# A change to a kernel

A Trainium2 kernel in Tile. Each change is traced through the code before it is run; then its result is given, and at the end why.

## The inputs

From the reference program:

~~~python
D_MODEL = 1024
BATCH = 1
SEQ = 1024
DEPTH = 1
ATT_GROUPS = ((128, 1), (512, 4), (2048, 16))
ATT_HEADS_PER_GROUP = 8
ATT_HEAD_DIM = 64
N_ATT_HEADS = len(ATT_GROUPS) * ATT_HEADS_PER_GROUP
ATT_QKV = N_ATT_HEADS * ATT_HEAD_DIM
ATT_WIDTH = ATT_HEADS_PER_GROUP * ATT_HEAD_DIM
ALIBI_MAX_EXP = 8.0
NEG_INF = -1e30
HGRN_EXPAND = 128
HGRN_HEADS = D_MODEL // HGRN_EXPAND
HGRN_KEY = HGRN_EXPAND
HGRN_VAL = D_MODEL // HGRN_HEADS
HGRN_FDIM = HGRN_HEADS * HGRN_KEY
HGRN_WIDTH = HGRN_HEADS * HGRN_VAL
HGRN_CHUNK = 64
D_FF = ((8 * D_MODEL + 3 * 256 - 1) // (3 * 256)) * 256
DEEPNORM_ALPHA = (2.0 * DEPTH) ** 0.25
DEEPNORM_BETA = (8.0 * DEPTH) ** -0.25
LN_EPS = 1e-5
RMS_EPS = 1e-6
IN_SPLITS = (ATT_QKV, ATT_QKV, ATT_QKV,
             HGRN_FDIM, HGRN_FDIM, HGRN_FDIM,
             HGRN_WIDTH, HGRN_WIDTH,
             D_MODEL, D_MODEL)
IN_COL_SCALE = (1.0, 1.0, DEEPNORM_BETA, 1.0, 1.0, 1.0, DEEPNORM_BETA, 1.0, 1.0, 1.0)
def setup_inputs(seed: int = 0) -> dict:
    key = jax.random.key(seed)
    ks = jax.random.split(key, 20)
    f32 = jnp.float32
    def nrm(k, shape, scale):
        return jax.random.normal(k, shape, f32) * scale
    x = nrm(ks[0], (BATCH, SEQ, D_MODEL), 1.0)
    ln_in_g = 1.0 + nrm(ks[1], (D_MODEL,), 0.02)
    ln_in_b = nrm(ks[2], (D_MODEL,), 0.02)
    piece_keys = jax.random.split(ks[3], len(IN_SPLITS))
    w_in = jnp.concatenate(
        [nrm(pk, (DEPTH, D_MODEL, c), (D_MODEL ** -0.5) * sc)
         for pk, c, sc in zip(piece_keys, IN_SPLITS, IN_COL_SCALE)], axis=-1)
    hgrn_lb = nrm(ks[4], (2, DEPTH + 1, HGRN_FDIM), 0.1)
    hgrn_norm_g = 1.0 + nrm(ks[5], (DEPTH, HGRN_VAL), 0.02)
    w_att_up = nrm(ks[6], (DEPTH, ATT_WIDTH, D_MODEL), ATT_WIDTH ** -0.5)
    w_hgrn_up = nrm(ks[7], (DEPTH, HGRN_WIDTH, D_MODEL), HGRN_WIDTH ** -0.5)
    w_o = nrm(ks[8], (DEPTH, D_MODEL, D_MODEL), (D_MODEL ** -0.5) * DEEPNORM_BETA)
    ln1_g = 1.0 + nrm(ks[9], (DEPTH, D_MODEL), 0.02)
    ln1_b = nrm(ks[10], (DEPTH, D_MODEL), 0.02)
    w_ffn_in = nrm(ks[11], (DEPTH, D_MODEL, 2 * D_FF), (D_MODEL ** -0.5) * DEEPNORM_BETA)
    w_ffn_out = nrm(ks[12], (DEPTH, D_FF, D_MODEL), (D_FF ** -0.5) * DEEPNORM_BETA)
    ln2_g = 1.0 + nrm(ks[13], (DEPTH, D_MODEL), 0.02)
    ln2_b = nrm(ks[14], (DEPTH, D_MODEL), 0.02)
    return {"x": x, "ln_in_g": ln_in_g, "ln_in_b": ln_in_b, "w_in": w_in,
            "hgrn_lb": hgrn_lb, "hgrn_norm_g": hgrn_norm_g,
            "w_att_up": w_att_up, "w_hgrn_up": w_hgrn_up, "w_o": w_o,
            "ln1_g": ln1_g, "ln1_b": ln1_b, "w_ffn_in": w_ffn_in, "w_ffn_out": w_ffn_out,
            "ln2_g": ln2_g, "ln2_b": ln2_b}
def setup_inputs(seed=0):
    import zlib
    import numpy as np
    out = dict(_drawn_inputs(seed))
    spreads = {}
    factors = {'hgrn_lb': 8.0,
     'hgrn_norm_g': 23.431,
     'ln1_g': 7.75,
     'ln1_b': 7.914,
     'ln2_g': 20.715,
     'ln2_b': 21.707,
     'w_att_up': 4.952}
    for name, (base, spread) in spreads.items():
        noise = np.random.default_rng([zlib.crc32(name.encode()), seed]).standard_normal(out[name].shape)
        drawn = base * np.exp(spread * noise) if base else spread * noise
        out[name] = __import__('jax').numpy.asarray(drawn.astype(out[name].dtype))
    for name, factor in factors.items():
        out[name] = (out[name] * factor).astype(out[name].dtype)
    return out
~~~

## The kernel

This version passes the check below. Parts that the changes do not touch are left out, as marked.

~~~python
import math
from contextlib import ExitStack
import numpy as np
import concourse.bass as bass
import concourse.tile as tile
from concourse import mybir
from concourse._compat import with_exitstack
F32 = mybir.dt.float32
F32R = mybir.dt.float32r
I32 = mybir.dt.int32
AF = mybir.ActivationFunctionType
OP = mybir.AluOpType
AX = mybir.AxisListType
PSUM = bass.MemoryType.PSUM
DRAM = bass.MemoryType.DRAM
D = 1024
T = 1024
KT = D // 128
HALF = 512
# ... lines 20 to 23 left out
LN_EPS = 1e-5
# ... lines 25 to 32 left out
def make_tables():
    p = np.arange(128)
    ident = np.eye(128, dtype=np.float32)
    parts = [ident]
    for tau in range(4):
        t = np.zeros((128, 128), np.float32)
        src = 32 * ((p // 4) % 4) + (8 * tau - 4 + p // 16) % 32
        t[src, p] = 1.0
        parts.append(t)
    i, u = p // 32, p % 32
    m = np.zeros((128, 8, 4, 2), np.float32)
    for tt in range(8):
        tok = (128 * tt - 64 + p) % T
        m[p, tt, tok % 4, tok // 512] = 1.0
    parts.append(m.reshape(128, 64))
    c = np.arange(256)
    rel = 64 + p[:, None] - c[None]
    parts.append(np.where(np.abs(rel) <= 64, -np.abs(rel), NEG).astype(np.float32))
    c = np.arange(192)
    for h in range(2):
        s = 128 * h + 4 * u + i
        rel = s[:, None] - (c[None] + 64 * h)
        parts.append(np.where(np.abs(rel) <= 64, -4 * np.abs(rel), NEG).astype(np.float32))
    c = np.arange(128)
    for h in range(2):
        e, il = i // 2, i % 2
        rel = 32 * h + u[:, None] - (c % 64)[None]
        same = il[:, None] == (c // 64)[None]
        parts.append(np.where(same, -16 * np.abs(rel), NEG).astype(np.float32))
    half = p // 64
# ... lines 63 to 69 stand in the diff
    evac_ahead = 1000
    def __init__(self, ctx, tc, x, ln_in_g, ln_in_b, w_in, hgrn_lb, hgrn_norm_g, w_att_up, w_hgrn_up,
                 w_o, ln1_g, ln1_b, w_ffn_in, w_ffn_out, ln2_g, ln2_b, tabs, out, dbg=None):
        self.tc, self.nc, self.ctx = tc, tc.nc, ctx
        self.x = x[0]
        self.ln = {"in": (ln_in_g, ln_in_b), "1": (ln1_g[0], ln1_b[0]), "2": (ln2_g[0], ln2_b[0])}
        self.w_in, self.lbw, self.ng = w_in[0], hgrn_lb, hgrn_norm_g[0]
        self.wa, self.wr, self.wo = w_att_up[0], w_hgrn_up[0], w_o[0]
        self.wfi, self.wfo, self.tabs, self.out = w_ffn_in[0], w_ffn_out[0], tabs, out[0]
# ... lines 79 to 83 left out
        self.cst = ctx.enter_context(tc.tile_pool(name="cst", bufs=1))
        self.tiny = ctx.enter_context(tc.tile_pool(name="tiny", bufs=1))
        self.pad(self.cst, CST_PAD)
        self.wpool = self.pool("wp", "right")
        self.wp = self.wpool.__enter__()
        dram = ctx.enter_context(tc.tile_pool(name="dram", bufs=1, space=DRAM))
        def scratch(name, n):
            if name in self.dbg:
                return [self.dbg[name][i] for i in range(n)]
            return [dram.tile([128, 1024], F32, name=f"{name}{i}") for i in range(n)]
# ... lines 94 to 100 stand in the diff
                     for h in range(8)]
        self.at_d = [{(k, g): dram.tile([128, T], F32, name=f"at{j}{k}{g}") for k in "qkv" for g in range(3)}
                     for j in range(4)]
        self.td = [dram.tile([128, 4, HALF], F32, name=f"td{i}") for i in range(3)]
        self.gd = {p: dram.tile([128, NF // 2, HALF], F32, name=f"gd{p}") for p in range(1, 8)}
        self.consts()
    def pad(self, pool, n):
        if n:
            self.nc.gpsimd.memset(pool.tile([128, n // 4], F32, name=f"pad{n}"), 0.0)
    def ps_pj(self, i=None):
        if i is None:
            self.npj += 1
            i = self.npj
        return self.psum.tile([128, HALF], F32, tag=f"pj{i % 4}", name="pj", bufs=1)
    def ps_sd(self):
        return self.psum.tile([128, HALF], F32, tag="sd", name="sd", bufs=4)
    def consts(self):
        nc, cst = self.nc, self.cst
        tb = cst.tile([128, 384], F32, name="tabs_sb")
        nc.scalar.dma_start(tb[:, 0:128], self.tabs[:, 0:128])
        def rest():
            nc.scalar.dma_start(tb[:, 128:192], self.tabs[:, 640:704])
            nc.scalar.dma_start(tb[:, 192:384], self.tabs[:, 1600:TABW])
        self.rest = rest
        o = 0
        def take(n):
            nonlocal o
            v = tb[:, o:o + n]
            o += n
            return v
        self.ident = take(128)
# ... lines 132 to 155 stand in the diff
        return t
    def stats(self, pool, y, tag):
        nc = self.nc
        st = self.tiny.tile([128, 2, 6], F32, name=f"bn{tag}", tag="bnst", bufs=3)
        for j in range(2):
            nc.vector.bn_stats(st[:, j, :], y[:, HALF * j:HALF * (j + 1)])
        mv = self.tiny.tile([128, 4], F32, name=f"mv{tag}", tag="bnmv", bufs=3)
        self.rstd(mv, st)
        return mv
    def rstd(self, mv, st):
        nc = self.nc
        nc.vector.bn_aggr(mv[:, 0:2], st)
        nc.vector.tensor_scalar(mv[:, 2:3], mv[:, 1:2], LN_EPS, None, op0=OP.add)
        nc.gpsimd.tensor_tensor(mv[:, 2:3], mv[:, 2:3], self.mhalf[:, 0:1], OP.pow)
    def split(self, hi, lo, src, eng_hi="act", eng_lo="pool", key=None):
        nc = self.nc
        if eng_hi == "act":
            nc.scalar.copy(hi, src)
        else:
            nc.vector.tensor_copy(hi, src)
        e = nc.gpsimd if eng_lo == "pool" else nc.vector
        ins = e.tensor_sub(lo, src, hi.bitcast(F32))
        if key:
            self.ordered(key, ins)
    def ordered(self, key, ins):
        last = self.issued.get(key)
        if last is not None:
            self.tc.add_manual_dep(ins.ins, last, mybir.DependencyInfo(
                mybir.DependencyClass.NoSync, mybir.DependencyReason.DATA), reason=f"order of {key}")
        self.issued[key] = ins.ins.name
        return ins
    def queued(self, dst, src):
        self.ordered("loads", self.nc.sync.dma_start(dst, src))
# ... lines 189 to 191 left out
    def weights(self, w, r0, nk, c0, pool=None, bufs=2):
# ... lines 193 to 196 left out
        for k0 in range(0, nk, 4):
            hi, lo = self.granules(pool)
            self.split(hi, lo, raw[:, k0:k0 + 4, :])
            out += [(hi[:, k, :], lo[:, k, :]) for k in range(4)]
        return out
    def mm3(self, ps, whi, wlo, xhi, xlo, first, last, **kw):
        nc = self.nc
        nc.tensor.matmul(ps, whi, xhi, start=first, stop=False, **kw)
        nc.tensor.matmul(ps, whi, xlo, start=False, stop=False, **kw)
        nc.tensor.matmul(ps, wlo, xhi, start=False, stop=last, **kw)
    def project(self, w, nk, c0, xhi, xlo, evac):
        self.project_many([(w, nk, c0, evac, self.weights(w, 0, nk, c0))], xhi, xlo)
    def project_many(self, jobs, xhi, xlo):
        for h in range(2):
            s = slice(HALF * h, HALF * (h + 1))
            for _, nk, _, evac, ws in jobs:
                ps = self.ps_pj()
                for k, (hi, lo) in enumerate(ws):
                    self.mm3(ps, hi, lo, xhi[:, k, s], xlo[:, k, s], k == 0, k == nk - 1)
                with self.tc.high_priority(offset=self.evac_ahead):
                    evac(h, ps)
    def normalise(self, pool, y, x, mv):
        nc = self.nc
        nc.vector.scalar_tensor_tensor(mv[:, 3:4], mv[:, 0:1], -1.0, mv[:, 2:3], op0=OP.mult, op1=OP.mult)
        nc.scalar.activation(y, x, AF.Identity, bias=mv[:, 3:4], scale=mv[:, 2:3])
    def transposed(self, pool, n, q, g, b, v=None, bufs=2, on_act=(1, 3, 6)):
        nc = self.nc
        ps = self.ps_sd()
        for k in range(4):
            nc.tensor.transpose(ps[:, 128 * k:128 * (k + 1)], n[:, 128 * (4 * q + k):128 * (4 * q + k + 1)],
                                self.ident)
        if v is None:
            v = pool.tile([128, 4, 128], F32, name="tsv", tag="tsv", bufs=bufs)
        for k in range(4):
            kk = 4 * q + k
            p = ps[:, 128 * k:128 * (k + 1)]
            if kk in on_act:
                nc.scalar.activation(v[:, k, :], p, AF.Identity, bias=b[:, kk:kk + 1], scale=g[:, kk:kk + 1])
# ... lines 235 to 303 stand in the diff
            yield
    @staticmethod
    def order_src(ps, g, kind):
        if g == 0:
            return ps
        if g == 1 and kind != "q":
            return ps.rearrange("p (s r) -> p r s", r=4)
        return ps.rearrange("p (u i r) -> p r i u", i=4, r=4)
    @staticmethod
# ... lines 313 to 318 left out
    def plain(self, dst, g=0, kind="v"):
        nc = self.nc
        def evac(l, ps, add):
            t = self.evh()
            o, s = self.order_dst(t, g, kind), self.order_src(ps, g, kind)
            if add is None:
                nc.scalar.copy(o, s)
            else:
                nc.vector.tensor_tensor(o, self.order_src(add, g, kind), s, OP.add)
            nc.sync.dma_start(dst[:, HALF * l:HALF * (l + 1)], t)
        return evac
    def tanhs(self, dst):
        nc = self.nc
        def evac(l, ps, add):
            t = self.evh()
            if add is not None:
                nc.vector.tensor_add(t, add, ps)
            nc.scalar.activation(t, ps if add is None else t, AF.Tanh, scale=0.5)
            nc.sync.dma_start(dst[:, HALF * l:HALF * (l + 1)], t)
        return evac
    def silu2(self, dst):
        nc = self.nc
        def evac(l, ps, add):
            t, x = self.evh(), ps
            if add is not None:
                x = add
                nc.vector.tensor_add(x, add, ps)
            nc.scalar.activation(t, x, AF.Tanh, scale=0.5)
            nc.vector.scalar_tensor_tensor(t, t, 1.0, x, op0=OP.add, op1=OP.mult)
            nc.sync.dma_start(dst[:, HALF * l:HALF * (l + 1)], t)
        return evac
    def tiles(self):
        out, units = [], []
        for i in range(4):
            for h in (2 * i, 2 * i + 1):
                d = self.hg_d[h]
                for n, col, f in (("t0", HF, self.tanhs), ("t1", HB, self.tanhs), ("q", HQ, self.silu2),
                                  ("v", HI, self.plain), ("g", HG, self.silu2)):
                    out.append((col + 128 * h, f(d[n])))
                units.append((len(out), h, self.hgrn_pre, self.hgrn_side))
            for g in (1, 2, 0):
                for kind, off in (("q", AQ), ("k", AK), ("v", AV)):
                    out.append((off + 512 * g + 128 * i, self.plain(self.at_d[i][kind, g], g, kind)))
                if g == 2:
                    units.append((len(out), i, self.att_pre, self.att_far))
            units.append((len(out), i, self.near_pre, self.att_near))
        for i in range(16):
# ... lines 366 to 386 stand in the diff
            n, g, p = seq[i]
            a = A[g]
            with early(n):
                if p == 6:
                    a["s1"] = self.blk.tile([128, 4, 128], F32, name="ws1", tag=f"s1{g}", bufs=1)
                    nc.vector.tensor_add(a["s1"], a["a21"], a["a22"])
                    nc.gpsimd.tensor_sub(a["a21"], a["a11"], a["a21"])
                    nc.vector.tensor_sub(a["a11"], a["s1"], a["a11"])
                    a["s3"], a["s2"] = a["a21"], a["a11"]
                elif p == 3:
                    nc.vector.tensor_sub(a["a12"], a["a12"], a["s2"])
                    a["s4"] = a["a12"]
        def prep(i):
# ... lines 400 to 430 stand in the diff
            for k in range(4):
                self.mm3(ps, hi[:, k, :], lo[:, k, :], xhi[:, k, :], xlo[:, k, :], p in (1, 2, 5) and k == 0, k == 3,
                         skip_group_check=True)
            pair = [f for _, f in tiles[4 * n + 2 * g:4 * n + 2 * g + 2]]
            with tc.high_priority(offset=self.evac_ahead):
                if p in (1, 6):
                    s["u"] = keep(ps, f"k1{g}")
                elif p == 5:
                    s["m5"] = keep(ps, f"k5{g}")
# ... lines 440 to 447 left out
            yield 4 * n + 2 * g + 2 if p == 4 else 0
# ... lines 449 to 459 left out
    def half3(self, name):
        return self.half(name).rearrange("p (k c) -> p k c", k=4)
    def fetch(self, n, name, src, halves=False):
        t = self.slot(n, name)
        if halves:
            for h in range(2):
                self.nc.sync.dma_start(t.rearrange("p (r h x) -> p h r x", r=4, h=2)[:, h],
                                       src[:, HALF * h:HALF * (h + 1)].rearrange("p (r x) -> p r x", r=4))
        else:
            self.nc.sync.dma_start(t, src)
        return t
    def turned(self, dst, cols):
        nc = self.nc
        for b in range(2):
            ps = self.ps_sd()
            for k in range(4):
                nc.tensor.transpose(ps[:, 128 * k:128 * (k + 1)], cols(4 * b + k), self.ident)
            nc.scalar.copy(dst[:, 4 * b:4 * b + 4, :], ps.rearrange("p (k d) -> p k d", k=4))
        return dst
    def att_small(self, n, w=8):
        return self.smt.tile([128, 2, w], F32, name=n, tag=n, bufs=1)
    def ttr(self, o, ps, bi, m):
        self.nc.vector.tensor_tensor_reduce(o, ps, bi, 1.0, -3e38, OP.add, OP.max, m)
    def att_bias(self, j, g):
        c0, c1 = ((0, 256), (256, 640), (640, 896))[g]
        n, two = c1 - c0, [self.half("bias") for _ in range(2 if g == 1 else 1)]
        out = [two[hd][:, 0:n] if g == 1 else two[0][:, n * hd:n * hd + n] for hd in range(2)]
        for hd, t in enumerate(out):
            self.nc.sync.dma_start(t, self.tabs[:, 704 + c0:704 + c1])
            self.nc.gpsimd.tensor_scalar(t, t, 8.0 * SLOPES[8 * g + 2 * j + hd], None, op0=OP.mult)
# ... lines 490 to 495 left out
    HD = (slice(0, 64), slice(64, 128))
    FAR = [(s, 128, s, 0) for s in (2, 3, 4, 5, 8)] + [(2, 640, 5, 640), (3, 640, 8, 640), (4, 640, 9, 0)]
# ... lines 498 to 500 left out
    def att_far(self, j, qk):
        nc, ident, HD, d = self.nc, self.ident, self.HD, self.at_d[j]
# ... lines 503 to 507 left out
        bias, bias2 = self.att_bias(j, 1), self.att_bias(j, 2)
        tiles = {n: self.slot(n, "pf") for n in (2, 3, 4, 5, 8)}
        tiles[9] = self.smt.tile([128, 256], F32, name="pf", tag="pf", bufs=1)
        nc.gpsimd.memset(LB, 0.0)
        def P1(r, hd):
            s, o = self.FAR[2 * r + hd][:2]
            return tiles[s][:, o:o + 384]
        def P2(r, hd):
            s1, _, s, o = self.FAR[2 * r + hd]
            if s1 != s:
                return tiles[s][:, o:o + 256].rearrange("p (e c) -> p e c", e=2)
            return tiles[s][:, 0:1024].rearrange("p (e c) -> p e c", e=2)[:, :, 0:128]
        yield 2
        for r in range(4):
            pss = [self.ps_sd() for _ in range(2)]
            for h in range(2):
                for hd, ps in enumerate(pss):
# ... lines 525 to 550 left out
        for r in range(4):
            for hd in range(2):
                s1, _, s2, _ = self.FAR[2 * r + hd]
# ... lines 554 to 597 left out
        O = [self.ps_sd(), self.ps_sd()]
# ... lines 599 to 615 left out
        OL = self.slot(7, "ol")
        for h in range(2):
            dst = OL[:, HALF * h:HALF * (h + 1)].rearrange("p (u i r) -> p r i u", i=4, r=4)
# ... lines 619 to 623 left out
        ps = self.ps_sd()
# ... lines 625 to 640 left out
    def att_near(self, j, pre):
        nc, ident, HD, d = self.nc, self.ident, self.HD, self.at_d[j]
        OL, N12, L12 = self.far
        q, k, bias = pre
# ... lines 645 to 648 left out
        def rows(tt, hd):
# ... lines 650 to 699 left out
        for tt in range(8):
# ... lines 701 to 705 left out
        def tile(tt, hd):
            return P[tt // 2][:, hd, tt % 2, :]
# ... lines 708 to 718 left out
        for tt in range(8):
            c = 128 * (tt % 4)
            nc.tensor.transpose(RL[tt // 4][:, c:c + 128], RB[:, tt].rearrange("p a d -> p (a d)"), ident)
        O = [self.ps_sd(), self.ps_sd()]
# ... lines 723 to 729 left out
        for n, (kt, o, c0, c1, t, p0) in enumerate(todo):
            for hd in range(2):
                first, last = id(o) not in begun, all(id(z[1]) != id(o) for z in todo[n + 1:])
# ... lines 733 to 735 left out
        cols = ((0, slice(64, 512), slice(0, 448)), (1, slice(0, 512), slice(448, 960)), (0, slice(0, 64), slice(960, 1024)))
        for b, src, dst in cols:
            nc.vector.tensor_mul(OL[:, dst], OL[:, dst], RL[b][:, src])
        for b, src, dst in cols:
# ... lines 740 to 742 left out
    def hgrn_setup(self):
        nc, cst = self.nc, self.cst1
# ... lines 745 to 773 left out
    def hgrn_dir(self, h, d, st):
        nc = self.nc
        ga, gb, gna = (z[:, d, h:h + 1] for z in (self.ga, self.gb, self.gna))
        t3 = st[f"t{d}"].rearrange("p (c i) -> p c i", i=128)
        q3 = st["q"].rearrange("p (c i) -> p c i", i=128)
        A = st["fa"][:, HALF * d:HALF * d + HALF].rearrange("p (c i) -> p c i", i=64)
# ... lines 780 to 790 left out
        nc.gpsimd.tensor_scalar(t3, t3, gna, ga, op0=OP.mult, op1=OP.add)
# ... lines 792 to 823 left out
    def hgrn_states(self, st, d, kT, vT):
# ... lines 825 to 827 left out
        E = None
        for b in range(2):
            ps = self.ps_sd().rearrange("p (k c) -> p k c", k=4)
            part = cs[4 * b:4 * b + 4]
# ... lines 832 to 834 left out
            for jj, c in enumerate(part):
                if E is not None:
                    nc.scalar.activation(S[:, c, :], E, AF.Copy, scale=dec[:, 1, c:c + 1])
                if c == cs[-1]:
                    continue
                En = self.sm.tile([128, 128], F32, name="hR", tag="hR", bufs=3)
                if E is None:
                    nc.vector.tensor_scalar(En, ps[:, jj, :], dec[:, 0, c:c + 1], None, op0=OP.mult)
                else:
                    nc.vector.scalar_tensor_tensor(En, E, dec[:, 1, c:c + 1], ps[:, jj, :], op0=OP.mult, op1=OP.add)
                    nc.vector.tensor_scalar(En, En, dec[:, 0, c:c + 1], None, op0=OP.mult)
                E = En
        return S
    def hgrn_scores(self, st, b):
        nc = self.nc
        px = self.ps_sd().rearrange("p (k c) -> p k c", k=4)
        py = self.ps_sd()[:, :256].rearrange("p (k c) -> p k c", k=4)
        N_, F_ = slice(0, 64), slice(64, 128)
        for jj in range(4):
            c = 4 * b + jj
            kf, qf, kb, qb = (st[n, d][:, c, :] for d in range(2) for n in ("ki", "qd"))
# ... lines 856 to 862 left out
        am = self.half3("ham")
# ... lines 864 to 868 left out
    def hgrn_out(self, st, b, am, vT, S):
        nc = self.nc
        po = self.ps_sd().rearrange("p (k c) -> p k c", k=4)
        for jj in range(4):
            c = 4 * b + jj
            terms = [(am[:, jj, :], vT[:, c, :])]
            if c > 0:
                terms.append((st["qd", 0][:, c, :], S[0][:, c, :]))
            if c < 7:
                terms.append((st["qd", 1][:, c, :], S[1][:, c, :]))
            for n, (l, r) in enumerate(terms):
                nc.tensor.matmul(po[:, jj, :], l, r, start=(n == 0), stop=(n == len(terms) - 1))
        ss = self.smt.tile([128, 4], F32, name="hss", tag="hss", bufs=2)
        sq, on = self.half3("hsq"), self.half3("hon")
        nc.scalar.activation(sq, po, AF.Square)
        nc.vector.tensor_reduce(ss, sq, AX.X, OP.add)
        nc.gpsimd.tensor_scalar(ss, ss, 1.0 / 128, RMS_EPS, op0=OP.mult, op1=OP.add)
        nc.gpsimd.tensor_tensor(ss, ss, self.mhalf[:, 0:4], OP.pow)
        nc.vector.tensor_mul(on, po, ss[:, :, None].to_broadcast([128, 4, 128]))
        return on
    def hgrn_side(self, h, st):
        nc = self.nc
        v = self.fetch(5, "hv", self.hg_d[h]["v"])
        st["fa"] = self.slot(6, "fa")
        for d in range(2):
            for _ in self.hgrn_dir(h, d, st):
                yield 1
            if d == 0:
                yield 1
        sg = self.fetch(8, "hg", self.hg_d[h]["g"])
        yield 1
        vT = self.turned(v.rearrange("p (k d) -> p k d", k=8), lambda c: v[:, 128 * c:128 * c + 128])
        k0 = self.hgrn_keys(st, 0)
        yield 3
        S = {0: self.hgrn_states(st, 0, k0, vT)}
        k1 = self.hgrn_keys(st, 1)
        yield 3
        S[1] = self.hgrn_states(st, 1, k1, vT)
        yield 3
        am = [self.hgrn_scores(st, b) for b in range(2)]
        yield -2
        on = [self.hgrn_out(st, b, am[b], vT, S) for b in range(2)]
        yield 2
        for b in range(2):
            pt = self.ps_sd()
            for jj in range(4):
                nc.tensor.transpose(pt[:, 128 * jj:128 * jj + 128], on[b][:, jj, :], self.ident)
            s = slice(HALF * b, HALF * (b + 1))
            nc.vector.scalar_tensor_tensor(sg[:, s], pt, self.ngc, sg[:, s], op0=OP.mult, op1=OP.mult)
        nc.scalar.dma_start(self.rec_d[h], sg)
    def pool(self, name, side="left"):
        return self.tc.tile_pool(name=name, bufs=1, side=side, reuse_waits="tile")
    def load_split(self, pool, src, hi, lo):
        raw = pool.tile([128, T], F32, name="st_raw", tag="st", bufs=4)
        self.nc.sync.dma_start(raw, src)
        self.split(hi, lo, raw)
    def phase1(self):
        tiles, units = self.tiles()
        blkpool, wspool, xpool = (self.pool(n, "right") for n in ("blk", "ws1", "xT"))
        self.blk, self.ws, xp = (z.__enter__() for z in (blkpool, wspool, xpool))
        self.xb = {n: [xp.tile([128, 4, HALF], F32R, name=f"x{n}{z}") for z in ("hi", "lo")]
                   for n in ("t4", "t3", "b22", "t1", "t2", "b21", "b11")}
        side = ExitStack()
        self.sm = self.evp = side.enter_context(self.pool("sm"))
# ... lines 933 to 947 stand in the diff
        for k in work:
            there = k or there
            if now:
                wait -= 1
                if wait <= 0:
                    w = next(now, None)
                    if w is None:
                        now = None
                    free = free or w is None or w < 0
                    wait = abs(w or 0)
            if units and there >= units[0][0]:
                n, i, fetch, rest = units[0]
                if free and pre is None:
                    pre = fetch(i)
                if now is None:
                    now, wait, free = rest(i, pre), 1, False
                    pre, units = None, units[1:]
            elif not units and not now:
                if late < 0:
                    pass
                elif late == 0:
# ... lines 969 to 971 left out
                    self.ah, self.al = (ap.tile([128, 4, T], F32R, name=z) for z in ("att_hi", "att_lo"))
                    rs = self.residual(self.sp, self.evp)
                elif late % 3 == 2:
                    next(rs, None)
                elif late % 6 == 4 and late <= 22:
                    i = late // 6
                    self.load_split(self.sp, self.att_d[i], self.ah[:, i, :], self.al[:, i, :])
                late += 1
        assert late > 23, late
        for z in (resp, xpool, wspool, blkpool):
            z.__exit__(None, None, None)
    def wo_chunk(self, hl, c):
        nc, wp = self.nc, self.wp
        hi, lo = hl
# ... lines 986 to 988 left out
        self.split(hi[:, :, s], lo[:, :, s], raw)
    def phase2(self):
        nc = self.nc
        gc, bc = self.col["g1"], self.col["b1"]
        with ExitStack() as es:
# ... lines 994 to 1008 left out
            def tgate(i):
                t = sp.tile([128, T], F32, name="tg", tag="st", bufs=4)
                nc.sync.dma_start(t, self.tg_d[i])
                return t
            for d in range(8):
                t = tgate(d)
                def evac(h, ps, d=d, t=t):
                    s = slice(HALF * h, HALF * (h + 1))
                    nc.vector.scalar_tensor_tensor(mrow(d, h), t[:, s], 1.0, ps, op0=OP.add, op1=OP.mult)
                self.load_split(sp, self.rec_d[d], self.rh[:, d, :], self.rl[:, d, :])
                self.project(self.wa, 4, 128 * d, self.ah, self.al, evac)
            wo = [[mp.tile([128, KT, HALF], F32R, name=f"wo0{n}") for n in ("hi", "lo")]]
            for d in range(8):
                t = tgate(8 + d)
                def evac(h, ps, d=d, t=t):
                    s = slice(HALF * h, HALF * (h + 1))
                    nc.vector.scalar_tensor_tensor(t[:, s], t[:, s], 1.0, ps, op0=OP.add, op1=OP.mult)
# ... lines 1026 to 1033 left out
            self.xb = {n: [hp.tile([128, 4, HALF], F32R, name=f"x{n}{z}") for z in ("hi", "lo")]
                       for n in ("t1", "b11", "b21", "t2")}
            wop = es.enter_context(self.pool("wop"))
            wo.append([wop.tile([128, KT, HALF], F32R, name=f"wo1{n}") for n in ("hi", "lo")])
# ... lines 1038 to 1041 left out
            def rest(t, y):
                with self.tc.high_priority(offset=2 * self.evac_ahead if t == 7 else 0):
                    mv = self.stats(yp, y, "1")
                    if t == 7:
                        nc.vector.tensor_scalar(y, y, mv[:, 0:1], mv[:, 2:3], op0=OP.subtract, op1=OP.mult)
                    else:
                        self.normalise(yp, y, y, mv)
                    on = (0, 1, 3, 4, 6, 7) if 4 <= t < 7 else (1, 3, 4, 6)
                    self.h1_blocks(yp, t, lambda q, v=None: self.transposed(yp, y, q, gc, bc, v, on_act=on),
                                   last=t >= 3)
                nc.scalar.dma_start(self.n1_d[t], y)
            for t in range(8):
                ms = []
                for k0 in (0, 4):
                    mh, ml = self.granules()
                    tk = slice(128 * (t % 4), 128 * (t % 4) + 128)
                    if t < 4:
                        for k in (0, 2):
                            self.split(mh[:, k:k + 2, :], ml[:, k:k + 2, :], m0[(k0 + k) // 2][:, :, tk],
                                       eng_lo="dve" if t == 0 and k0 else "pool")
# ... lines 1062 to 1092 left out
    PRODUCTS = {5: ("s1", "t1"), 1: ("a11", "b11"), 2: ("a12", "b21"), 6: ("s2", "t2"), 3: ("s4", "b22"),
                7: ("s3", "t3"), 4: ("a22", "t4")}
    def h1_blocks(self, pool, t, v, last=False):
        nc = self.nc
        c = slice(128 * (t % 4), 128 * (t % 4) + 128)
        def put(name, v):
            hi, lo = self.xb[name]
            self.split(hi[:, :, c], lo[:, :, c], v,
                       eng_lo="dve" if last else "pool")
# ... lines 1102 to 1109 left out
        def less(o, a, i, name):
            hi, lo = (z[:, :, c].bitcast(F32) for z in self.xb[name])
            nc.vector.tensor_sub(o, a, hi)
            nc.vector.tensor_sub(o, o, lo)
        t1, t2 = tmp(), tmp()
        b12 = v(0)
        less(t1, b12, 0, "b11")
        b22 = v(1)
# ... lines 1118 to 1120 left out
        t3 = tmp()
# ... lines 1122 to 1124 left out
        t4 = tmp()
        hi, lo = (z[:, :, c].bitcast(F32) for z in self.xb["b21"])
# ... lines 1127 to 1138 left out
    def wino_project(self, raws, evac, ahead=0):
        nc = self.nc
        A = {"sum": lambda: self.ws.tile([128, 4, 128], F32, name="wsum", tag="wsum", bufs=3)}
# ... lines 1142 to 1145 left out
        def product(n, bank, first):
            a, b = self.PRODUCTS[n]
            hi, lo = self.granules()
# ... lines 1149 to 1157 left out
        def keep(ps, pool=None, tag="wkeep", bufs=3):
# ... lines 1159 to 1190 left out
    def ffn_in(self):
        nc = self.nc
        with ExitStack() as es:
            hb = es.enter_context(self.pool("h1b"))
            for n in ("b22", "t3", "t4"):
                self.xb[n] = [hb.tile([128, 4, HALF], F32R, name=f"x{n}{z}") for z in ("hi", "lo")]
# ... lines 1197 to 1218 left out
            def sums(f):
                a11, a21, a12, a22 = (acts[f - 1 + i][:, HALF * l:HALF * (l + 1)] for i in range(2) for l in range(2))
                t = fp.tile([128, T], F32, name="fs", tag="fgl", bufs=2)
                s4 = fp.tile([128, T], F32, name="fs4", tag="fgh", bufs=2)[:, 0:HALF]
                s1, s2 = (t[:, HALF * i:HALF * (i + 1)] for i in range(2))
                nc.vector.tensor_add(s1, a21, a22)
                nc.vector.tensor_sub(a21, a11, a21)
                nc.vector.tensor_sub(s2, s1, a11)
                nc.vector.tensor_sub(s4, a12, s2)
                for p, z in ((5, s1), (6, s2), (7, a21), (3, s4)):
                    nc.sync.dma_start(self.gd[p][:, f // 2], z)
# ... lines 1230 to 1234 left out
            for i, n in enumerate(("b22", "t3", "t4")):
                for k in (0, 2):
# ... lines 1237 to 1239 left out
                    hi, lo = self.xb[n]
# ... lines 1241 to 1276 left out
    def ffn_out(self):
        nc, NP = self.nc, NF // 2
        with ExitStack() as es:
# ... lines 1280 to 1282 left out
            EARLY = len(self.first_rows)
            W = {(z, f): place(z, f) for z in ("11", "21", "12", "22") for f in range(NP) if z[0] == "2" or f >= EARLY}
# ... lines 1285 to 1289 left out
            def load(z, f):
                i, k = int(z[0]) - 1, int(z[1]) - 1
                r = 128 * (2 * f + i)
                self.queued(W[z, f], self.wfo[r:r + 128, HALF * k:HALF * (k + 1)])
            seq = [(p, f) for p in (1, 2, 6, 5, 3, 7) for f in range(NP)]
# ... lines 1295 to 1299 left out
            loaded, raws, ready, last, t2s = 0, {}, {}, {}, {}
            order = [("t1", f) for f in range(EARLY)] + [("t2", f) for f in range(EARLY)]
# ... lines 1302 to 1317 left out
            def pair(src):
                n = src.shape[1]
                hi, lo = (self.ws.tile([128, HALF], F32R, name=f"g{tag}", tag=tag, bufs=3)[:, :n]
# ... lines 1321 to 1323 left out
            def weights(src):
                hi, lo = (z.rearrange("p k c -> p (k c)") for z in self.granules())
# ... lines 1326 to 1334 left out
                    t2s[f] = fob.tile([128, HALF], F32, name="t2", tag="t2", bufs=NP)
                out, x, y = {"t1": (b["11"], b["12"], b["11"]), "t2": (t2s.get(f), b["22"], b["11"]),
                             "t4": (b["21"], b["21"], t2s.get(f)), "t3": (b["12"], b["22"], b["12"])}[z]
                self.ordered("sums", nc.vector.tensor_sub(out, x, y))
            def prep(i):
                nonlocal loaded
                if i >= len(seq):
                    return
                p, f = seq[i]
                a = acts(p, f)
                while loaded < min(len(loads), 4 + 3 * i // 2):
                    load(*loads[loaded])
                    loaded += 1
                src = t2s[f] if p == 6 else W[{1: "11", 2: "21", 5: "11", 7: "12", 3: "22"}[p], f]
                ready[i] = a, weights(src)
                for z in todo.get(i, ()):
                    extra(*z)
# ... lines 1352 to 1360 left out
            def finish(t):
                y, halves = Y[t], t > 5
                mv = self.tiny.tile([128, 4], F32, name="mv2", tag="bnmv", bufs=3)
# ... lines 1364 to 1456 left out
def kernel(**inputs):
# ... lines 1458 to 1461 left out
    for name in _INS + ["tabs"]:
        a = make_tables() if name == "tabs" else np.ascontiguousarray(inputs[name])
        arrays[f"in_{name}_dram"] = a
        args.append(nc.dram_tensor(f"in_{name}_dram", a.shape, mybir.dt.from_np(a.dtype), kind="ExternalInput").ap())
    args.append(nc.dram_tensor("out_0_dram", (1, T, D), F32, kind="ExternalOutput").ap())
# ... lines 1467 to 1470 left out
~~~

## The check

Each version is built for the chip and then run in the instruction-level simulator with its race detector on. The run must end, and the outputs must be finite and agree with the reference within bounds. A version can fail by a data race, a semaphore race, a deadlock, NaN or inf, wrong values, a read of memory that it has not written, or a refusal by the build. The simulator fills memory that was never written with NaN and refuses most reads of bytes that still belong to an earlier tile. Tile gives a tile its slot at its first write; tiles of one tag take their slots in the order in which the code first writes them, while other ready work may be reordered; a deadlock over slots is found when the kernel is built.

## Change 1, to the kernel above

~~~diff
--- before.py
+++ after.py
@@ -63,7 +63,7 @@
     parts.append(((p[:, None] <= p[None]) | (half[:, None] > half[None])).astype(np.float32))
     parts.append(((p % 64)[:, None] >= np.arange(64)[None]).astype(np.float32))
     return np.ascontiguousarray(np.concatenate(parts, axis=1), dtype=np.float32)
-CST_PAD = 160
+CST_PAD = 32
 SMT_PAD = 832
 TABW = 128 * 5 + 64 + 256 + 384 + 256 + 192
 class Block:
@@ -94,7 +94,6 @@
         self.att_d = scratch("att", 4)
         self.rec_d = scratch("rec", 8)
         self.tg_d = scratch("tg", 16)
-        self.ah_d = scratch("ah", 8)
         self.n1_d = scratch("n1", 8)
         self.ahs_d = scratch("ahs", 8)
         self.hg_d = [{n: dram.tile([128, T], F32, name=f"hg{h}{n}") for n in ("t0", "t1", "q", "v", "g")}
@@ -132,24 +131,32 @@
         self.selA = take(64)
         self.mx = take(128).bitcast(I32)
         self.my = take(64).bitcast(I32)
+        self.mv0 = cst.tile([128, 8, 4], F32, name="mv0")
         self.mhalf = cst.tile([128, 8], F32, name="mhalf")
         nc.vector.memset(self.mhalf, -0.5)
     def columns(self, pool):
-        nc = self.nc
-        rows = pool.tile([128, 128], F32, name="vrows")
-        at, r = {}, 0
-        for name, src, n in (("gin", self.ln["in"][0], 8), ("bin", self.ln["in"][1], 8), ("g1", self.ln["1"][0], 8),
-                             ("b1", self.ln["1"][1], 8), ("lb", self.lbw, 32), ("ng", self.ng, 1)):
-            nc.scalar.dma_start(rows[r:r + n, :], bass.AP(tensor=src.tensor, offset=src.offset, ap=[[128, n], [1, 128]]))
-            at[name] = r
-            r += n
-        ps = self.ps_sd()
-        nc.tensor.transpose(ps[:, :r], rows[:r, :], self.ident[:r, :r])
+        nc, parts = self.nc, []
         a, b = self.cst.tile([128, 32], F32, name="vc"), self.cst1.tile([128, 33], F32, name="vc1")
-        nc.vector.tensor_copy(a, ps[:, 0:32])
-        nc.vector.tensor_copy(b, ps[:, 32:65])
-        self.col = {n: a[:, at[n]:at[n] + 8] for n in ("gin", "bin", "g1", "b1")}
+        self.col = {n: a[:, 8 * i:8 * i + 8] for i, n in enumerate(("gin", "bin", "g1", "b1"))}
         self.lbraw, self.ngraw = b[:, 0:32], b[:, 32:33]
+        for k, names in enumerate(((("in", 0), ("in", 1)), (("1", 0), ("1", 1), self.lbw, self.ng))):
+            rows, r = pool.tile([64, 128], F32, name=f"vrows{k}"), 0
+            for z in names:
+                src, n = (self.ln[z[0]][z[1]], 8) if isinstance(z, tuple) else (z, 32 if z is self.lbw else 1)
+                nc.scalar.dma_start(rows[r:r + n, :], bass.AP(tensor=src.tensor, offset=src.offset,
+                                                              ap=[[128, n], [1, 128]]))
+                r += n
+            parts.append((rows, r))
+            yield
+        for k, (rows, r) in enumerate(parts):
+            ps = self.ps_sd()
+            nc.tensor.transpose(ps[:, :r], rows[:r, :], self.ident[:r, :r])
+            if k == 0:
+                nc.vector.tensor_copy(a[:, 0:16], ps[:, 0:16])
+            else:
+                nc.vector.tensor_copy(a[:, 16:32], ps[:, 0:16])
+                nc.vector.tensor_copy(b, ps[:, 16:49])
+            yield
     def vec_bcast(self, pool, src, name):
         t = pool.tile([128, D], F32, name=name)
         self.nc.scalar.dma_start(t, bass.AP(tensor=src.tensor, offset=src.offset, ap=[[0, 128], [1, D]]))
@@ -235,69 +242,119 @@
             else:
                 nc.vector.tensor_scalar(v[:, k, :], p, g[:, kk:kk + 1], b[:, kk:kk + 1], op0=OP.mult, op1=OP.add)
         return v
-    def phase0(self, pool):
-        nc, kept, rest = self.nc, [], []
+    def phase0(self, pool, work):
+        nc = self.nc
+        E = mybir.EngineType
+        xs, v = [], {}
         def hold(n):
-            t = pool.tile([128, D], F32, name=n, tag="xt", bufs=7)
+            t = pool.tile([128, D], F32, name=n, tag="xt", bufs=6)
             return t, [t[:, HALF * i:HALF * (i + 1)].rearrange("p (k c) -> p k c", k=4) for i in range(2)]
-        xs = []
-        def load():
-            tt = len(xs)
-            if tt < 8:
+        def load(n):
+            for _ in range(n):
+                tt = len(xs)
                 xs.append(hold("xt"))
                 for h in range(2 if tt == 0 else 1):
                     s = slice(HALF * h, HALF * (h + 1)) if tt == 0 else slice(0, D)
-                    nc.sync.dma_start(xs[tt][0][:, s], self.x[128 * tt:128 * (tt + 1), s])
-        for tt in range(8):
-            for _ in range(4 if tt == 0 else 1):
-                load()
-            xt, (t1, t2) = xs[tt]
-            if tt == 0:
-                self.columns(pool)
-                gc, bc = self.col["gin"], self.col["bin"]
-            if tt == 1:
-                self.rest()
-            mv = self.stats(pool, xt, "0")
-            self.normalise(pool, xt, xt, mv)
-            nc.scalar.dma_start(self.ah_d[tt], xt)
+                    self.queued(xs[tt][0][:, s], self.x[128 * tt:128 * (tt + 1), s])
+        def stats(tt):
+            st = self.tiny.tile([128, 2, 6], F32, name="bn0", tag="bnst", bufs=3)
+            for j in range(2):
+                nc.vector.bn_stats(st[:, j, :], xs[tt][0][:, HALF * j:HALF * (j + 1)])
+            mv = self.mv0[:, tt, :]
+            nc.vector.bn_aggr(mv[:, 0:2], st)
+            nc.gpsimd.tensor_scalar(mv[:, 2:3], mv[:, 1:2], LN_EPS, None, op0=OP.add)
+            nc.gpsimd.tensor_tensor(mv[:, 2:3], mv[:, 2:3], self.mhalf[:, 0:1], OP.pow)
+            nc.gpsimd.tensor_scalar(mv[:, 3:4], mv[:, 0:1], mv[:, 2:3], -1.0, op0=OP.mult, op1=OP.mult)
+        def norm(tt, q):
+            x, mv = xs[tt][0][:, HALF * q:HALF * (q + 1)], self.mv0[:, tt, :]
+            nc.scalar.activation(x, x, AF.Identity, bias=mv[:, 3:4], scale=mv[:, 2:3])
+        def put(tt, name, src, lo="dve"):
             c = slice(128 * (tt % 4), 128 * (tt % 4) + 128)
-            def put(name, v, c=c):
-                hi, lo = self.xb[name]
-                self.split(hi[:, :, c], lo[:, :, c], v, eng_lo="dve")
-            if tt < 4:
-                v = [self.half3("v11"), self.half3("v21") if tt == 0 else
-                     pool.tile([128, 4, 128], F32, name=f"v21{tt}")]
-                kept.append(v)
-                for q, n in enumerate(("b11", "b21")):
-                    self.transposed(pool, xt, q, gc, bc, v[q], on_act=(1, 3, 4, 6))
-                    put(n, v[q])
-                yield
-                continue
-            b11, b21 = kept[tt - 4]
+            hi, low = self.xb[name]
+            self.split(hi[:, :, c], low[:, :, c], src, eng_lo=lo)
+        def turn(tt, q, dst, act):
+            gc, bc = self.col["gin"], self.col["bin"]
+            return self.transposed(pool, xs[tt][0], q, gc, bc, dst, on_act=[4 * q + k for k in act])
+        cols = self.columns(pool)
+        with self.tc.manual_schedule(engines={E.PE, E.DVE, E.Activation, E.Pool}):
+            load(4)
+            next(cols)
+            next(work)
+            load(2)
+            next(work)
+            for tt in range(4):
+                v[tt] = self.half3("v11"), self.half3("v21") if tt == 0 else \
+                    pool.tile([128, 4, 128], F32, name=f"v21{tt}")
+            stats(0)
+            next(cols)
+            next(cols)
+            norm(0, 0)
+            norm(0, 1)
+            turn(0, 0, v[0][0], (1, 3))
+            stats(1)
+            put(0, "b11", v[0][0], "pool")
+            norm(1, 0)
+            stats(2)
+            turn(1, 0, v[1][0], (1, 3))
+            norm(2, 0)
+            put(1, "b11", v[1][0], "pool")
+            stats(3)
+            turn(2, 0, v[2][0], (1, 3))
+            put(2, "b11", v[2][0])
+            norm(3, 0)
+            next(work)
+            turn(3, 0, v[3][0], (0, 1, 3))
+            put(3, "b11", v[3][0])
+            next(work)
+            norm(1, 1)
+            turn(0, 1, v[0][1], (1, 3))
+            put(0, "b21", v[0][1])
+            norm(2, 1)
+            turn(1, 1, v[1][1], (1, 3))
+            put(1, "b21", v[1][1])
+            norm(3, 1)
+            turn(2, 1, v[2][1], (1, 3))
+            put(2, "b21", v[2][1])
+            turn(3, 1, v[3][1], (1, 3))
+            put(3, "b21", v[3][1])
+        self.rest()
+        next(cols)
+        load(2)
+        for tt in range(4, 8):
+            b11, b21 = v[tt - 4]
+            stats(tt)
+            for q in range(2):
+                norm(tt, q)
+            t1, t2 = xs[tt][1]
             _, (b12, b22) = hold("vt")
-            self.transposed(pool, xt, 0, gc, bc, b12, on_act=(0, 1, 3))
+            turn(tt, 0, b12, (0, 1, 3))
             nc.vector.tensor_sub(t1, b12, b11)
-            put("t1", t1)
-            self.transposed(pool, xt, 1, gc, bc, b22, on_act=(4, 5, 7))
+            turn(tt, 1, b22, (0, 1, 3))
             nc.vector.tensor_sub(t2, b22, t1)
-            put("t2", t2)
-            rest.append((put, b12, b22, b21, b11))
-        for put, b12, b22, b21, b11 in rest:
-            nc.vector.tensor_sub(b12, b22, b12)
-            put("t3", b12)
-        for put, b12, b22, b21, b11 in rest:
-            put("b22", b22)
-        for put, t3, b22, b21, b11 in rest:
-            nc.vector.tensor_sub(b21, b21, b11)
-            nc.vector.tensor_sub(b21, b21, t3)
-            put("t4", b21)
+            put(tt, "t2", t2)
+            put(tt, "t1", t1, "pool")
+            nc.gpsimd.tensor_sub(b12, b22, b12)
+            nc.vector.tensor_sub(b21, b21, t2)
+            v[tt] = b12, b22, b21
+            for _ in range(2):
+                next(work)
+        for i, name in enumerate(("t3", "b22", "t4")):
+            for tt in range(4, 8):
+                put(tt, name, v[tt][i])
+            if i < 2:
+                next(work)
+                next(work)
+        for _ in cols:
+            pass
     def residual(self, pool, vecs):
         nc = self.nc
         g, b = self.ln["in"]
         gb, bb = self.vec_bcast(vecs, g, "ginb"), self.vec_bcast(vecs, b, "binb")
         for tt in range(8):
             a = pool.tile([128, D], F32, name="a0", tag="st", bufs=4)
-            nc.sync.dma_start(a, self.ah_d[tt])
+            nc.sync.dma_start(a, self.x[128 * tt:128 * (tt + 1), :])
+            mv = self.mv0[:, tt, :]
+            nc.scalar.activation(a, a, AF.Identity, bias=mv[:, 3:4], scale=mv[:, 2:3])
             nc.vector.scalar_tensor_tensor(a, a, ALPHA, gb, op0=OP.mult, op1=OP.mult)
             nc.vector.scalar_tensor_tensor(a, bb, ALPHA, a, op0=OP.mult, op1=OP.add)
             nc.scalar.dma_start(self.ahs_d[tt], a)
@@ -366,21 +423,37 @@
             out.append((GA + 128 * i, self.tanhs(self.tg_d[i])))
         return out, units
     ORDER = (1, 2, 6, 5, 7, 3, 4)
-    def block(self, n, g, name):
-        t = self.blk.tile([128, 4, 128], F32, name=f"w{name}", tag=f"{name}{g}", bufs=1)
+    def block(self, n, g, name, pool=None):
+        if pool is None:
+            t = self.blk.tile([128, 4, 128], F32, name=f"w{name}", tag=f"{name}{g}", bufs=1)
+        else:
+            t = pool.tile([128, 4, 128], F32, name="wfirst", tag="wfirst", bufs=3)
         c, r = self.cols[4 * n + 2 * g + int(name[1]) - 1], HALF * (int(name[2]) - 1)
-        self.nc.sync.dma_start(t, self.w_in[r:r + HALF, c:c + 128].rearrange("(k p) c -> p k c", p=128))
+        self.queued(t, self.w_in[r:r + HALF, c:c + 128].rearrange("(k p) c -> p k c", p=128))
         return t
-    def stream(self, tiles):
+    def stream(self, tiles, pool):
         nc, tc = self.nc, self.tc
         self.cols = [c for c, _ in tiles]
-        seq = [(n, g, p) for n in range(len(tiles) // 4) for p in self.ORDER for g in range(2)]
+        O = self.ORDER
+        order = [(n, O[:2]) for n in (0, 1)] + [(n, O[2:]) for n in (0, 1)] + [(n, O) for n in range(2, len(tiles) // 4)]
+        seq = [(n, g, p) for n, part in order for p in part for g in range(2)]
         after = {6: "a11", 7: "a21", 3: "a12", 4: "a22"}
-        A = [{b: self.block(0, g, b) for b in ("a11", "a12", "a21", "a22")} for g in range(2)]
-        state = [{}, {}]
+        A, first = [{}, {}], {}
+        for b in ("a11", "a12"):
+            for g in range(2):
+                A[g][b] = self.block(0, g, b)
+        yield
+        for n, b in ((1, "a11"), (0, "a21"), (0, "a22")):
+            for g in range(2):
+                if n:
+                    first[g, 1] = self.block(n, g, b, pool)
+                else:
+                    A[g][b] = self.block(n, g, b)
+        yield
+        state = [[{}, {}], [{}, {}]]
         ready = {}
         def early(n):
-            return tc.high_priority(offset=self.evac_ahead if n else 0)
+            return tc.high_priority(offset=self.evac_ahead if n > 1 else 0)
         def sums(i):
             if i >= len(seq):
                 return
@@ -400,31 +473,34 @@
             if i >= len(seq):
                 return
             n, g, p = seq[i]
+            if n == 1 and p == 2:
+                first[g, 2] = self.block(1, g, "a12", pool)
             with early(n):
                 ready[i] = self.granules()
-                self.split(*ready[i], A[g][self.PRODUCTS[p][0]])
+                self.split(*ready[i], first[g, p] if n == 1 and p < 3 else A[g][self.PRODUCTS[p][0]])
             if p in after and 4 * n + 4 < len(tiles):
                 A[g][after[p]] = self.block(n + 1, g, after[p])
-        def bank(n, g, b):
-            return self.ps_pj(2 * g + (n + b) % 2)
+        def bank(n, g, p):
+            if (n, p) in ((0, 5), (1, 2)):
+                return self.ps_sd()
+            return self.ps_pj(2 * g + (n + (p == 1)) % 2)
         def keep(ps, tag):
             t = self.ws.tile([128, HALF], F32, name="wkeep", tag=tag, bufs=1)
             nc.scalar.copy(t, ps)
             return t
         for i in range(3):
             prep(i)
+        yield
         for i, (n, g, p) in enumerate(seq):
-            if i == 2:
-                for j in range(4, 7):
-                    sums(j)
-                prep(4)
-            if i >= 2:
+            late = i + 5 < len(seq) and seq[i + 5][0::2] == (1, 6)
+            if not late:
                 sums(i + 5)
-            if i != 1:
-                prep(i + 3)
-            s = state[g]
-            if p in (1, 2):
-                s[p] = bank(n, g, p)
+            prep(i + 3)
+            if late:
+                sums(i + 5)
+            s = state[n % 2][g]
+            if p in (1, 2) or p == 5 and n < 2:
+                s[min(p, 2)] = bank(n, g, p)
             ps = s[1 if p in (1, 6, 7, 4) else 2]
             hi, lo = ready.pop(i)
             xhi, xlo = self.xb[self.PRODUCTS[p][1]]
@@ -933,15 +1009,9 @@
         self.smt = side.enter_context(self.pool("smt"))
         self.pad(self.smt, SMT_PAD)
         self.cst1 = side.enter_context(self.pool("cst1"))
-        work = self.stream(tiles)
         with self.pool("p0") as p0:
-            norm = self.phase0(p0)
-            for _ in range(4):
-                next(norm)
-            for _ in range(2):
-                next(work)
-            for _ in norm:
-                pass
+            work = self.stream(tiles, p0)
+            self.phase0(p0, work)
         self.hgrn_setup()
         self.slp = side.enter_context(self.pool("slp"))
         there, wait, pre, now, late, free = 0, 0, None, None, -4, True
~~~

### Trace

1. The diff, hunk by hunk.
- `CST_PAD` goes from 160 to 32.
- The `ah_d` DRAM scratch goes.
- `mv0` [128,8,4] is added to `cst`, and `columns` becomes a generator with two row tiles and two `sd` banks.
- `phase0` is rewritten: `xt` has 6 slots, statistics sit in `mv0`, and a `manual_schedule` region covers four engines. `residual` renormalises raw `x`.
- `block` and `stream` put loads on the "loads" chain, add the tag `wfirst` (3 slots in `p0`), interleave n=0 and n=1, and place some products in `sd`.
- `phase1` opens `p0` and passes it to both.

2. Space. In `cst` the pad loses 128 bytes and `mv0` takes 8·4·4 = 128, so later addresses stand. Old `p0`: 7·4096 + 512 + 3·2048 = 35328 bytes per partition. New: 6·4096 + 2·512 + 3·2048 + 3·2048 = 37888, up 2560. `slp` opens after `p0` closes; its printed slots reach number 8, and nine slots would be 36864. The bodies of `slot`, `half` and `granules` are left out, so the total cannot be formed. This stays a residual risk.

3. `columns`. The first `next` loads 16 rows, the second loads 8+8+32+1 = 49 rows into a 64-row tile. The third transposes part 0 into `a[:, 0:16]`, and the fourth, after `self.rest()`, fills `a[:, 16:32]` and `b` from `ps[:, 16:49]`, 33 columns. Does any turn read `gin` too early? Both `next(cols)` calls after `stats(0)` precede `turn(0, 0, ...)`. `self.col` exists from the first `next`. `lbraw` and `ngraw` are written before `self.hgrn_setup()`. Closed.

4. Statistics. `mv[:, 3:4]` becomes mean · rstd · (-1), the old bias. The new GpSimd operands are SBUF tiles; GpSimd already runs `tensor_scalar` with pointer scalars on `t3`, and the Trainium skill's GPSIMD page bars only PSUM. That page also warns that consecutive Pool instructions are no barrier between cores; here each lane reads its own partition, and Tile tracks the dependency. `stats(tt)` always precedes `norm(tt, 0)`, so the in-place normalisation does not spoil the statistics.

5. The manual region. Could fixed engine orders form a cycle? Each engine follows one code order, so only a slot wait pointing forward could. Six `xt` tiles fill six slots, with no reuse inside. Nine `sd` uses (one column bank, eight turns) are each evacuated just after their transposes. The third `next(work)` runs `prep(0..2)`; the fourth runs i=0, which calls `prep(3)` before product 0. If `prep(3)` had to wait for product 0's granules, that product needs only split 0 and `b11`, both earlier. `b11` is complete then: `put(3, "b11", v[3][0])` stands before that `next(work)`. Closed on printed lines; the text of `manual_schedule` itself is not shown.

6. `xt` after the region. x6 and x7 take slots freed by x0 and x1, whose last reads are `turn(0,1)` and `turn(1,1)`. At tt=4 and 5 the `vt` tiles take those of x2 and x3. At tt=6 and 7 they need x4 and x5, whose last readers are `put(tt, "t1", ...)` and the subtraction using `t2`, both already issued. The final live set is four `vt` plus x6 and x7: six. No wait points forward.

7. The algebra. `t1` = b12−b11 overwrites the first half of `xt` after `turn(tt, 0, ...)` has read it, and `t2` = b22−t1 overwrites the second half after `turn(tt, 1, ...)`. GpSimd makes t3 = b22−b12. The old t4 was b21−b11−(b22−b12), which equals b21−t2, the new line. Each `put` of `b21` into `xb` precedes the in-place change. Values agree.

8. Product order against the writes of `xb`. `seq` is 0-3: n=0, p=1,2; 4-7: n=1, p=1,2; 8,9: n=0 p=6; 10,11: p=5; 12,13: p=7; 14,15: p=3; 16,17: p=4; then 18-27 for n=1. The tt loop runs i=1,2 / 3,4 / 5,6 / 7,8. i=8 reads `t2`: the tt=7 put precedes it. After the `t3` puts come i=9 (`t2`) and i=10 (`t1`); after the `b22` puts come i=11 (`t1`) and i=12 (`t3`). `t4` is first read at i=16, after its puts. No early read; the first nonzero yield is at i=16, so `phase0` swallows none.

9. Weight blocks. Does n=1 find its own blocks? p=1 and p=2 use `first`, and `after` loads the rest. The fourth `wfirst` tile, at `prep(7)`, needs the slot of `first[0, 1]`, last read by the split in `prep(4)`. For index 18 the sums need `a22` of n=1, loaded by `prep(16)` at i=13; there `late` is true and `prep` runs before `sums`. At i=14 the same holds for index 19. For n=2, index 32 is summed at i=27, after `prep(26)` at i=23.

10. The load chain. The n=1 `a11` load comes at `prep(8)`, i=5, while `s2`, the old `a11` tile, is read by `sums(14)` at i=9. The load therefore waits on later code and holds every later load behind it. Does `sums(14)` need any of those? It reads n=0's `a12`, loaded before, and `s2` from `sums(8)` at i=3. All earlier `wfirst` and x loads precede this link. The same test for n=1: `sums(24)` at i=19 needs `a12` from `prep(14)`, ahead of the `a11` load of `prep(18)`. No cycle.

11. Banks. n=0 p=1 takes pj 2g+1 until i=16/17; n=0 p=2 takes pj 2g, evacuated before n=1 p=1 takes it at i=4/5. n=1 p=2 and n=0 p=5 use `sd`, the latter pair live from i=10/11 to 14/15, leaving two `sd` banks. n=1 p=5 takes pj 2g+1 at i=20 after i=16/17. n=2 takes pj 2g+1 at i=28 and pj 2g at i=30, after i=24 and 26. p=5 starts with `p in (1, 2, 5) and k == 0`, so the move to a fresh bank loses nothing; p=6, 7 and 4 stay in n's own bank 1. Each accumulating tile has its own bank, so no `first_mm` clears a neighbour, as the Trainium skill's PSUM page requires.

12. Kept tiles. Tag `k10` holds m1 of n=0 (i=0), m1 of n=1 (i=4), u of n=0 (i=8), then u of n=1 (i=18). The visible schedule consumes each by p=2 or p=3 (i=2, 6, 14, 24). `state[n % 2]` keeps the two n apart, and n=2 reuses entry 0 after n=0 ends at i=17. Evacuations now run during `phase0`; `evh` is left out, so whether it shares slots with the five held halves cannot be tested.

13. `residual` reads input `x` and `mv0` columns 2 and 3, which live in `cst` for the whole kernel; the values equal the dropped `ah_d`. No printed line still reads `ah_d`.

14. Weighing. No fault is established. The riskiest new access is the `a11` reload in an ordered chain while `s2` is still to be read, closed by `nc.vector.tensor_sub(a["a12"], a["a12"], a["s2"])`, which needs no later load. The 2560 bytes in `p0` and the unseen `evh` and `manual_schedule` remain. The forecast is a pass.

Verdict before the run: it passes the check (chance of passing: 76 in 100).

### Result

The version passed the check.

## Why change 1 passed

A near version read memory that it had not written, or went out of bounds:

~~~text
RuntimeError: Attempt to read data for sbuf tensor xb11hi_227 (id: 22) accessed memory that's partially uninitialized
~~~

From that version to this one:

~~~diff
--- before.py
+++ after.py
@@ -491,7 +491,12 @@
         for i in range(3):
             prep(i)
+        yield
         for i, (n, g, p) in enumerate(seq):
-            sums(i + 5)
+            late = i + 5 < len(seq) and seq[i + 5][0::2] == (1, 6)
+            if not late:
+                sums(i + 5)
             prep(i + 3)
+            if late:
+                sums(i + 5)
             s = state[n % 2][g]
             if p in (1, 2) or p == 5 and n < 2:
~~~

The place most likely to break was the point where the first product is traced relative to the four writes of `b11`. The third `next(work)` stands after `norm(3, 0)`, before `turn(3, 0, ...)` and `put(3, "b11", v[3][0])`. The bare `yield` after `prep(0..2)` stops the generator there, so only weight splits are traced. Product i=0 comes with the fourth `next(work)`, after the last `b11` put.

Without that `yield`, the third `next(work)` ran on into i=0. Its `mm3` reads all 512 columns of `b11`, while the puts of tt=0 to 2 had written only columns 0 to 383. That fits the message, "partially uninitialized" on `xb11hi_227`. A read traced before its write gets no dependency on it, so scheduling cannot repair the order. The rule comes from the code's program order, the language's access-history tracking and the message.

The `late` swap in the same hunk guards something else. At i=13, `sums(18)` needs n=1's `a22`, which `prep(16)` loads in that same trip. With the old order it would take n=0's tile under that name: likely wrong values, not run separately.

On a chip. No chip run of this version is shown, and a pass in the simulator leaves that open.

The trace in hindsight. The forecast was right. Step 5 decided it: the third `next(work)` ends after `prep(0..2)`, and product 0 follows `put(3, "b11", ...)`. Step 9 also found the other protected order, `prep(16)` before `sums(18)` at i=13. Step 14 named the `a11` reload as riskiest, whereas the near version broke at the boundary closed in step 5.

Step 12 rested on left-out lines for where the kept tiles are consumed and for `evh`; step 2 guessed nine slots; step 5 took `manual_schedule` unseen. The pass settles, for the simulator, that space fits, that no slot deadlock arises and that those doubts cause no failure.

To carry over. When generators interleave producers and consumers, map each `next` to the exact loop trip it runs, and check that every column read there was written earlier in traced order; moving one `yield` shifts every later trip.
